# A change to a kernel

A Trainium2 kernel in Tile. Each change is traced through the code before it is run; then its result is given, and at the end why.

## The inputs

From the reference program:

~~~python
D_MODEL = 1024
BATCH = 1
SEQ = 512
DEPTH = 1
CTX_LEN = 256
GRID_W = 64
D_MIX = D_MODEL
D_ATTN = D_MIX // 2
D_CONV = D_MIX - D_ATTN
HEAD_DIM = 64
N_Q_HEADS = D_ATTN // HEAD_DIM
N_KV_HEADS = 2
GROUP = N_Q_HEADS // N_KV_HEADS
ROPE_AXIS_DIM = HEAD_DIM // 2
ROPE_THETA = 10000.0
Q_BLOCK = 128
CONV_WIDTH = 31
CONV_PAD = (CONV_WIDTH - 1) // 2
EPS = 1e-6
Q_LO, Q_HI = 0, D_ATTN
K_LO, K_HI = Q_HI, Q_HI + N_KV_HEADS * HEAD_DIM
V_LO, V_HI = K_HI, K_HI + N_KV_HEADS * HEAD_DIM
ZA_LO, ZA_HI = V_HI, V_HI + D_ATTN
GLU_LO, GLU_HI = ZA_HI, ZA_HI + 2 * D_CONV
ZC_LO, ZC_HI = GLU_HI, GLU_HI + D_CONV
D_IN = ZC_HI
DEPTH_2 = 2
BLOCK_Q = 128
LN_EPS = 1e-5
N_SB_HEADS = D_MODEL // (2 * HEAD_DIM)
N_DSA_HEADS = D_MODEL // (2 * HEAD_DIM)
N_IDX_HEADS = 4
IDX_DIM = 64
DSA_TOPK_MAX = 256
N_DIFF_HEADS = D_MODEL // (2 * HEAD_DIM)
DIFF_DIM = HEAD_DIM
D_FF = ((-(-8 * D_MODEL // 3)) + 255) // 256 * 256
SB_W = N_SB_HEADS * HEAD_DIM
DSA_W = N_DSA_HEADS * HEAD_DIM
def setup_inputs(seed=0):
    out = dict(first_inputs(seed))
    for name, value in second_inputs(seed + 1).items():
        if name != "x":
            out[name + "_2"] = value
    return out
def setup_inputs(seed=0):
    import zlib
    import numpy as np
    out = dict(_drawn_inputs(seed))
    spreads = {}
    factors = {'ctx': 3.462,
     'b_mod': 3.222,
     'norm_w': 3.027,
     'q_norm_w': 8.0,
     'k_norm_w': 8.0,
     'conv_b': 7.337,
     'conv_ln_w': 4.039,
     'conv_ln_b': 8.0,
     'b_pw': 6.151,
     'b_mod_2': 3.605,
     'lam_q1_2': 5.914,
     'lam_k1_2': 4.616,
     'lam_q2_2': 4.326,
     'lam_k2_2': 8.0,
     'subln_g_2': 23.225}
    for name, (base, spread) in spreads.items():
        noise = np.random.default_rng([zlib.crc32(name.encode()), seed]).standard_normal(out[name].shape)
        drawn = base * np.exp(spread * noise) if base else spread * noise
        out[name] = jnp.asarray(drawn.astype(out[name].dtype))
    for name, factor in factors.items():
        out[name] = (out[name] * factor).astype(out[name].dtype)
    return out
~~~

## The kernel

This version passes the check below. Parts that the changes do not touch are left out, as marked.

~~~python
import math
import numpy as np
import concourse.bacc as bacc
import concourse.bass as bass
import concourse.tile as tile
from concourse import mybir
from concourse.bass_utils import run_bass_kernel_spmd
F = mybir.dt.float32
R = mybir.dt.float32r
BF = mybir.dt.bfloat16
I32 = mybir.dt.int32
AF = mybir.ActivationFunctionType
OP = mybir.AluOpType
AX = mybir.AxisListType.X
PSUM = bass.MemoryType.PSUM
P = 128
T = 512
D = 1024
KT = D // P
CTX = 256
DFF = 2816
FT = DFF // P
CW = 31
TOPK = 128
ALPHA = 4.0 ** 0.25
NEG = -1.0e30
TWO_PI = 2.0 * math.pi
VECS = {}
def _vec_layout():
    off = 0
    for name, n in (
        ("norm_w", 8), ("b_mod", 24), ("conv_w", 4 * CW), ("conv_b", 4), ("conv_ln_w", 4), ("conv_ln_b", 4),
        ("b_pw", 4), ("q_norm_w", 1), ("k_norm_w", 1), ("c", 8), ("c_ctx", 8), ("c_2", 8), ("b_mod_2", 96),
        ("ln_mix_g", 16), ("ln_mix_b", 16), ("ln_ffn_g", 16), ("ln_ffn_b", 16), ("subln_g", 1),
        ("lam", 256), ("inv", 1),
    ):
        VECS[name] = (off, n)
        off += n
    return off
NVEC = _vec_layout()
ROPE_PERM = np.concatenate([np.arange(0, 16), np.arange(32, 48), np.arange(16, 32), np.arange(48, 64)])
SHUF = [(i + 16) % 32 for i in range(32)]
class Kern:
    def __init__(self, nc, tc, d, dbg=None):
        self.nc, self.tc, self.d, self.dbg = nc, tc, d, dbg
        self.n = 0
        self.fill = []
    def nm(self, s):
        self.n += 1
        return f"{s}_{self.n}"
    def t(self, tag, bufs, name, dt=F, shape=(P, T)):
        return self.ph.tile(list(shape), dt, tag=tag, bufs=bufs, name=self.nm(name))
    def L(self, name):
        return self.lnp.tile([P, 256], F, tag="l", name=self.nm(name))
    def H(self, name):
        return self.hp.tile([P, T], R, tag="h", name=self.nm(name))
    def S(self, name, n=8):
        return self.sml.tile([P, n], F, tag="S", name=self.nm(name))
    def C(self, name, shape, dt=F):
        return self.cst.tile(list(shape), dt, tag=name, name=name)
    def pg(self, name="g"):
        return self.psg.tile([P, T], F, tag="g", name=self.nm(name))
    def ps(self, name="s"):
        w, n = self.pcfg["s"]
        return self.pph.tile([P, w * T], F, tag="s", bufs=n, name=self.nm(name))
    def pt(self, name="t"):
        return self.pph.tile([P, T], F, tag="t", bufs=self.pcfg["t"], name=self.nm(name))
    def pm(self, name="m"):
        return self.pph.tile([P, T], F, tag="m", bufs=self.pcfg["m"], name=self.nm(name))
    def vec(self, name, i=0, n=1):
        o, _ = VECS[name]
        return self.v[:, o + i:o + i + n]
    def low(self, n=4000):
        return self.tc.high_priority(-n)
    def boost(self, n=3000):
        return self.tc.high_priority(n)
    def tick(self, n=1):
        for _ in range(n):
            if self.fill:
                self.fill.pop(0)()
    def mm(self, out, lhsT, rhs, start, stop):
        self.nc.tensor.matmul(out, lhsT, rhs, start=start, stop=stop, skip_group_check=True)
    def hi(self, out, src, eng="act"):
        if eng == "act":
            self.nc.scalar.copy(out, src)
        else:
            self.nc.vector.tensor_copy(out, src)
    def lo(self, out, src, hi, eng="dve"):
        e = self.nc.vector if eng == "dve" else self.nc.gpsimd
        e.tensor_sub(out, src, hi.bitcast(F))
    def tt(self, out, a, b, op, eng="dve"):
        e = self.nc.vector if eng == "dve" else self.nc.gpsimd
        e.tensor_tensor(out, a, b, op)
    def stt(self, out, a, s, b, op0, op1):
        self.nc.vector.scalar_tensor_tensor(out, a, s, b, op0=op0, op1=op1)
    def ts(self, out, a, s1, s2=None, op0=OP.mult, op1=None, eng="dve"):
        e = self.nc.vector if eng == "dve" else self.nc.gpsimd
        if op1 is None:
            e.tensor_scalar(out, a, s1, None, op0=op0)
        else:
            e.tensor_scalar(out, a, s1, s2, op0=op0, op1=op1)
    def act_(self, out, a, f, bias=0.0, scale=1.0, accum=None):
        kw = {} if accum is None else {"accum_out": accum}
        self.last = self.nc.scalar.activation(out, a, f, bias=bias, scale=scale, **kw)
        return self.last
    def exp_ln_tables(self):
        with self.tc.issue_after(self.last.ins):
            self.nc.scalar.preload_act_table_set("natural_log_exp_and_others")
    def dump(self, name, ap):
        if self.dbg is not None and name in self.dbg:
            self.nc.sync.dma_start(self.dbg[name], ap)
    def load_w(self, src, nel, eh="act", el="pool"):
        raw = self.wraw.tile([P, 1024], F, tag="wr", name=self.nm("wr"))
        self.nc.sync.dma_start(raw[:, :nel], src)
        wh = self.whl.tile([P, 1024], R, tag="wh", name=self.nm("wh"))
        wl = self.whl.tile([P, 1024], R, tag="wl", name=self.nm("wl"))
        with self.boost():
            self.hi(wh[:, :nel], raw[:, :nel], eh)
            self.lo(wl[:, :nel], raw[:, :nel], wh[:, :nel], el)
        return wh, wl
    def gemm(self, out, w, xs, sl, start=True, stop=True):
        wh, wl = w
        nk = len(xs)
        for i, (xh, xl) in enumerate(xs):
            a = slice(i * P, (i + 1) * P)
            self.mm(out, wh[:, a], xh[:, sl], start and i == 0, False)
            self.mm(out, wh[:, a], xl[:, sl], False, False)
            self.mm(out, wl[:, a], xh[:, sl], False, stop and i == nk - 1)
    def gemm_full(self, src, xs, sl, name="g", eh="act", el="pool"):
        p = self.pg(name)
        n = sl.stop - sl.start
        K = len(xs)
        for k0 in range(0, K, 8):
            k1 = min(K, k0 + 8)
            w = self.load_w(src[:, k0 * P:k1 * P], (k1 - k0) * P, eh, el)
            self.gemm(p[:, :n], w, xs[k0:k1], sl, start=k0 == 0, stop=k1 == K)
        self.tick()
        return p
    def gemm_v(self, src, xs, name, put):
        ws = [self.load_w(src[kh], 1024) for kh in range(2)]
        for tp in range(2):
            p = self.pg(name)
            for t in range(2):
                tok = slice((2 * tp + t) * P, (2 * tp + t + 1) * P)
                o = p[:, t * 256:(t + 1) * 256]
                for kh in range(2):
                    wh, wl = ws[kh]
                    for i in range(4):
                        xh, xl = xs[4 * kh + i]
                        b = slice(i * 256, (i + 1) * 256)
                        f, e = kh == 0 and i == 0, kh == 1 and i == 3
                        self.mm(o, xh[:, tok], wh[:, b], f, False)
                        self.mm(o, xl[:, tok], wh[:, b], False, False)
                        self.mm(o, xh[:, tok], wl[:, b], False, e)
            with self.boost():
                put(tp, p)
            self.tick()
    def setup(self):
        nc, d = self.nc, self.d
        self.v = self.C("vec", [P, NVEC])
        nc.sync.dma_start(self.v, d["vec"])
        self.ident = self.C("ident", [P, P])
        nc.sync.dma_start(self.ident, d["ident"])
        self.identb = self.C("identb", [P, P], BF)
        nc.vector.tensor_copy(self.identb, self.ident)
        self.ones = self.C("ones", [P, P])
# ... lines 167 to 220 left out
        self.act_(self.c2, sn, AF.Sin, bias=self.halfpi, scale=-1.0)
    def silu_col(self, cols, st):
        self.nc.vector.memset(st, 0.0)
        for i, c in enumerate(cols):
            self.act_(st[:, :, i], c, AF.Silu)
        return st
    def mod_round(self, src, st, nch, bias, out, raws=(("wm", 2, 1024),)):
# ... lines 228 to 258 left out
        return [(lambda k=k, j2=j2: step(k, j2)) for k in range(KT) for j2 in range(0, nch, 2)] + [end]
    def mods2(self, l, raw):
        m = self.C(f"mod2_{l}", [P, 48])
        rounds = []
# ... lines 263 to 265 left out
            def plus(r=r):
                for i in ((8,), (16,), (32, 40))[r]:
                    self.ts(m[:, i:i + 8], m[:, i:i + 8], 1.0, None, OP.add)
# ... lines 269 to 271 left out
    def rstd(self, out, src, eps, scale, t, newton=True):
        epst = {1e-6: self.eps6, 1e-5: self.eps5}[eps]
        self.act_(t, src, AF.Ln, bias=epst, scale=scale)
        self.act_(out, t, AF.Exp, scale=-0.5)
        if newton:
            self.stt(t, out, -0.5 * scale, out, OP.mult, OP.mult)
            self.stt(t, src, eps / scale, t, OP.add, OP.mult)
            self.stt(out, t, 1.5, out, OP.add, OP.mult)
    def block1(self, x):
        nc, d = self.nc, self.d
        ALL = slice(0, T)
# ... lines 283 to 325 left out
        for i in range(2):
            self.stt(A1[i], m1[i][:, 8:16], 1.0, nw, OP.add, OP.mult)
        def norm_split(src, w, a, b, oh, ol, eng, el):
            t = gt("un")
            if eng == "act":
                self.act_(t[:, :w], src, AF.Identity, bias=b, scale=a)
            else:
                self.ts(t[:, :w], src, a, b, OP.mult, OP.add)
            self.hi(oh, t[:, :w], "dve")
            self.lo(ol, t[:, :w], oh, el)
# ... lines 336 to 350 left out
        gate = m1[0][:, 16:24]
        r2, md = self.mods2(0, [[("qst", 4, T)]] * 3)
        self.fill = self.mod_round(d["w_mod"][:, :, 2048:3072], st, 2, self.vec("b_mod", 16, 8), [gate], [("qst", 4, T)]) + r2[0]
        W = d["w_in1"]
# ... lines 355 to 360 left out
        def head_norm(p, wcol, n, pool=None):
            sq = gt("hsq")
            self.act_(sq[:, :n], p, AF.Square)
            pp = (pool or self.pt)("hss")
            self.mm(pp[:, :n], self.blk, sq[:, :n], True, True)
            rs = gt("hrs")
            self.rstd(rs[:, :n], pp[:, :n], 1e-6, 1.0 / 64, sq[:, :n])
            self.stt(rs[:, :n], p, wcol, rs[:, :n], OP.mult, OP.mult)
            return rs
        KX = [[self.t("kv", 9, "kxh", R), self.t("kv", 9, "kxl", R)] for j in range(2)]
        KC = [self.t("kv", 9, "kc", R) for j in range(2)]
        KC = [[t[:, 0:CTX], t[:, CTX:T]] for t in KC]
        V = [self.t("kv", 9, "V", R) for j in range(3)]
        def vslot(i, j):
            return V[i // 2][:, (i % 2) * 256 + j * 128:(i % 2) * 256 + (j + 1) * 128]
        def put_kv(kn, n, dst):
            for j in range(2):
                a = slice(64 * j, 64 * j + 64)
                o = slice(64 - 64 * j, 128 - 64 * j)
                kh, kl = dst[j]
                self.hi(kh[a], kn[a, :n], "act")
                self.hi(kh[o], kn[a, :n], "dve")
                self.lo(kl[a], kn[a, :n], kh[a], "dve")
                self.lo(kl[o], kn[a, :n], kh[a], "dve")
        def put_v(p, n, i0):
            vs = gt("vs")
            self.act_(vs[:, :n], p, AF.Copy, scale=0.5)
            t = self.pt("vt")
            for i in range(n // P):
                nc.tensor.transpose(t[:, i * P:(i + 1) * P], vs[:, i * P:(i + 1) * P], self.ident)
            for i in range(n // P):
                dst = V[(i0 + i) // 2][:, ((i0 + i) % 2) * 256:((i0 + i) % 2 + 1) * 256].rearrange("p (j h e) -> p j h e", j=2, h=2)
                s = t[:, i * P:(i + 1) * P].rearrange("p (j e) -> p j e", j=2)
                self.hi(dst[:, :, 0, :], s, "act")
                self.lo(dst[:, :, 1, :], s, dst[:, :, 0, :], "dve")
# ... lines 396 to 407 left out
        cat = [None] * 8
        zs = [None] * 4
        gl = [None] * 4
        cv = [None] * 4
        def silu2(p, tag, bufs, name):
            t = self.t(tag, bufs, name)
            self.act_(t, p, AF.Tanh, scale=0.5)
            self.stt(t, t, 1.0, p, OP.add, OP.mult)
            return t
        def glu(i):
            pb = self.gemm_full(W[14 + i], u, ALL, "gb")
            sg = self.t("cvt", 1, "sg")
            with self.boost():
                self.act_(sg, pb, AF.Tanh, scale=0.5)
            pa = self.gemm_full(W[10 + i], u, ALL, "ga")
            gl[i] = self.t("gl", 4, "glu")
            with self.boost():
                self.stt(gl[i], sg, 1.0, pa, OP.add, OP.mult)
# ... lines 426 to 452 left out
        def attend(m):
            oh, ol = self.t("cat", 8, "cath", R), self.t("cat", 8, "catl", R)
            for hh in range(2):
                stq = qst[2 * m + hh]
                j = (2 * m + hh) // 4
                o = None
                for half in range(2):
                    pr = self.attend_probs(stq, half, KX[j], KC[j])
                    pts = []
                    for k2 in range(3):
                        t = self.pt("pt")
                        for kt in (2 * k2, 2 * k2 + 1):
                            for qt in range(2):
                                c = (kt % 2) * 256 + qt * P
                                nc.tensor.transpose(t[:, c:c + P], pr[qt][:, kt * P:(kt + 1) * P], self.ident)
                        ph, pl = self.t("pt", 8, "ph", R), self.t("pt", 8, "pl", R)
                        self.hi(ph, t, "act")
                        self.lo(pl, t, ph, "dve")
                        pts.append((ph, pl))
                    if o is None:
                        o = self.pt("o1")
                    oo = o[:, half * 256:(half + 1) * 256]
                    for kt in range(6):
                        c = slice((kt % 2) * 256, (kt % 2 + 1) * 256)
                        ph, pl = pts[kt // 2]
                        self.mm(oo, vslot(kt, j), ph[:, c], kt == 0, False)
                        self.mm(oo, vslot(kt, j), pl[:, c], False, kt == 5)
                self.head_out(o, hh, oh, ol, zs[m])
            cat[m] = (oh, ol)
        glu(0)
        with self.low():
            conv(0)
        self.tick(8)
        wk = self.load_w(W[4], 1024)
        p = self.pg("kc")
        self.gemm(p[:, :CTX], wk, uc, slice(0, CTX))
        put_kv(head_norm(p[:, :CTX], self.vec("k_norm_w"), CTX), CTX, KC)
        p = self.pg("kx")
        self.gemm(p, wk, u, ALL)
        kr = head_norm(p, self.vec("k_norm_w"), T)
        self.rope(kr, self.c1, self.s1, kr, gt)
        put_kv(kr, T, KX)
        wv = self.load_w(W[5], 1024)
        p = self.pg("vc")
        self.gemm(p[:, :CTX], wv, uc, slice(0, CTX))
        put_v(p[:, :CTX], CTX, 4)
        p = self.pg("vx")
        self.gemm(p, wv, u, ALL)
        put_v(p, T, 0)
        self.tick(100)
        query_gate(0)
        for m in range(4):
            attend(m)
            if m < 3:
                glu(m + 1)
                with self.low():
                    (conv_pool if m + 1 == 2 else conv)(m + 1)
                query_gate(m + 1)
        zc = [silu2(self.gemm_full(W[18 + i], u, ALL, "zc"), "gl", 4, "zcs") for i in range(4)]
        self.tick(100)
        self.fill = r2[1] + r2[2]
        for m in range(KT):
            p = self.pg("ya")
            self.gemm(p, self.load_w(d["w_out"][m][:, 0:512], 512), cat[:4], ALL)
            self.stt(x[m], p, gate[:, m:m + 1], x[m], OP.mult, OP.add)
            self.tick(2)
        with self.boost():
            for sl in (slice(0, 256), slice(256, 512)):
                sm = self.L("lsum")
                for i in range(4):
                    self.ln_sum(sm, cv, i, sl)
                self.ln_core(cv, sl, 1e-6, sm, 512)
            yl = []
            for i in range(4):
                self.ts(cv[i], cv[i], self.vec("conv_ln_w", i), self.vec("conv_ln_b", i), OP.mult, OP.add)
                sl = silu2(cv[i], "gt", 4, "ys")
                h, l = self.t("pt", 8, "yh", R), self.t("pt", 8, "yl", R)
                self.hi(h, sl, "dve")
                self.lo(l, sl, h, "pool")
                yl.append((h, l))
        for i in range(4):
            pw = self.gemm_full(d["w_pw"][i], yl, ALL, "pw")
            y = zc[i]
            self.stt(y, pw, bpw2[:, i:i + 1], y, OP.add, OP.mult)
            h, l = self.t("kv", 9, "cath", R), self.t("kv", 9, "catl", R)
            self.act_(h, y, AF.Copy, scale=0.25)
            self.stt(l, y, 0.25, h.bitcast(F), OP.mult, OP.subtract)
            cat[4 + i] = (h, l)
            self.tick(2)
        return cat, gate, md
    def attend_probs(self, stq, half, kx, kc):
        nc = self.nc
        sc = None
        sx = []
        for qt in range(2):
            qs = stq[:, (2 * half + qt) * P:(2 * half + qt + 1) * P]
            s = self.ps("s1")
            self.mm(s, qs, kx[0], True, False)
            self.mm(s, qs, kx[1], False, True)
            sx.append(s)
        sc = self.ps("s1c")
        for qt in range(2):
            qs = stq[:, (2 * half + qt) * P:(2 * half + qt + 1) * P]
# ... lines 556 to 574 left out
    def rope(self, src, c, s, out, tm):
        sh = tm("sh")
        self.nc.vector.stream_shuffle(sh, src, SHUF)
        self.tt(out, src, c, OP.mult, "pool")
        self.tt(sh, sh, s, OP.mult, "dve")
        self.tt(out, out, sh, OP.add, "pool")
    def rope_psum(self, p, scale, tm):
        out = tm("rp")
        with self.boost():
            self.act_(out, p, AF.Copy, scale=scale)
        self.rope(out, self.c2, self.s2, out, tm)
        return out
    def split_stack(self, src, bufs):
        t1, t2 = self.t("qst", bufs, "qa", R), self.t("qst", bufs, "qb", R)
        self.hi(t1[0:64], src[0:64], "act")
        self.hi(t2[64:128], src[64:128], "act")
        self.lo(t1[64:128], src[0:64], t1[0:64], "dve")
        self.lo(t2[0:64], src[64:128], t2[64:128], "dve")
        return t1, t2
    def softmax(self, s, e, n):
        nc = self.nc
        m = self.S("m")
        nc.vector.tensor_reduce(m[:, 0:1], s, axis=AX, op=OP.max, negate=True)
        self.act_(e[:, :n], s, AF.Exp, bias=m[:, 0:1], accum=m[:, 1:2])
        nc.vector.reciprocal(m[:, 2:3], m[:, 1:2])
        self.ts(e[:, :n], e[:, :n], m[:, 2:3], 1.0, OP.mult, OP.mult, "pool")
        return e
    def head_out(self, o, hh, oh, ol, zs=None):
        nc = self.nc
        a = slice(64 * hh, 64 * hh + 64)
        f = self.t("o", 2, "of")
        b = slice(64 - 64 * hh, 128 - 64 * hh)
        nc.scalar.copy(f[b], o[64:128])
        self.tt(f[a], o[0:64], f[b], OP.add)
        if zs is not None:
            self.tt(f[a], f[a], zs[a], OP.mult, "pool")
        self.hi(oh[a], f[a], "act")
        self.lo(ol[a], f[a], oh[a], "dve")
    def ln_sum(self, sm, r, i, sl):
        if i == 1:
            self.tt(sm, r[0][:, sl], r[1][:, sl], OP.add)
        elif i > 1:
            self.tt(sm, sm, r[i][:, sl], OP.add)
    def ln_core(self, r, sl, eps, sm, n):
        nt = len(r)
        p = self.pt("lmean")
        self.mm(p[:, 0:256], self.nmean[n], sm, True, True)
        q = p[:, 256:512]
        acc = [None, None]
        for i in range(nt):
            self.tt(r[i][:, sl], r[i][:, sl], p[:, 0:256], OP.add)
            sq = self.L("lsq")
            self.act_(sq, r[i][:, sl], AF.Square)
            j = i % 2
            if acc[j] is None:
                acc[j] = sq
            else:
                self.tt(acc[j], acc[j], sq, OP.add)
        for j in range(2):
            self.mm(q, self.ones, acc[j], j == 0, j == 1)
        rs = self.L("lrs")
        self.rstd(rs, q, eps, 1.0 / n, sm)
        for i in range(nt):
            self.tt(r[i][:, sl], r[i][:, sl], rs, OP.mult)
    def hsplit(self, src, a, b, oh, ol, tm, el="pool"):
        h = tm("h")
        self.act_(h, src, AF.Identity, bias=b, scale=a)
        self.hi(oh, h, "dve")
        self.lo(ol, h, oh, el)
    def affine(self, name, g, b, sc, sh):
        a, c = self.C(name + "a", [P, 8]), self.C(name + "c", [P, 8])
        self.tt(a, g, sc, OP.mult)
        self.tt(c, b, sc, OP.mult)
        self.tt(c, c, sh, OP.add)
        return a, c
    def even(self, h):
        nc, d = self.nc, self.d
        ALL = slice(0, T)
        W = d["w_even"]
        gt = lambda n, dt=F: self.t("gt", 5, n, dt)
        kk = self.rope_psum(self.gemm_full(W[12], h, ALL, "kk"), 1.0, gt)
        KD = [self.t("kd", 5, "kdh", R), self.t("kd", 5, "kdl", R)]
        KI = [self.t("kd", 5, "kih", R), self.t("kd", 5, "kil", R)]
        for (kh, kl), a, o in ((KD, slice(0, 64), slice(64, 128)), (KI, slice(64, 128), slice(0, 64))):
# ... lines 659 to 669 left out
        VD = self.t("kd", 5, "vd", R)
# ... lines 671 to 677 left out
        for m in range(2):
            qi += list(self.split_stack(self.rope_psum(self.gemm_full(W[13 + m], h, ALL, "qi"), 0.125, gt), 4))
        mask = [self.m_qk]
        for qt in range(1, 4):
            n = (qt + 1) * P
            acc = self.t("sc", 3, "sc")
            for hh in range(4):
                s = self.ps("ix")
                qs = qi[hh][:, qt * P:(qt + 1) * P]
                self.mm(s[:, :n], qs, KI[0][:, :n], True, False)
                self.mm(s[:, :n], qs, KI[1][:, :n], False, True)
                if hh == 0:
                    self.ts(acc[:, :n], s[:, :n], 0.0, wix[:, qt, hh:hh + 1], OP.max, OP.mult)
                else:
                    rl = self.t("at", 12, "rl")
                    self.act_(rl[:, :n], s[:, :n], AF.Relu)
                    self.stt(acc[:, :n], rl[:, :n], wix[:, qt, hh:hh + 1], acc[:, :n], OP.mult, OP.add)
            with self.low(1500):
                nc.gpsimd.affine_select(acc[:, :n], acc[:, :n], [[-1, n]], OP.is_ge, -3.0e38, base=qt * P, channel_multiplier=1)
                for r in range(TOPK // 8):
                    m8 = self.sml.tile([P, 8], F, tag="m8", name=self.nm("m8"))
# ... lines 699 to 701 left out
                self.ts(mk[:, :n], acc[:, :n], -3.2e38, NEG, OP.is_gt, OP.mult)
            mask.append(mk)
        cat = [None] * 8
        VS = [[None] * 2 for t in range(4)]
        def vsb(c):
            for t in range(4):
                VS[t][c] = self.t("vs", 8, "vsb", R)
            def put(tp, p):
                for t in range(2):
                    dst = VS[2 * tp + t][c].rearrange("p (j h e) -> p j h e", j=4, h=2)
                    s = p[:, t * 256:(t + 1) * 256].rearrange("p (j e) -> p j e", j=4)
                    self.hi(dst[:, :, 0, :], s, "act")
                    self.lo(dst[:, :, 1, :], s, dst[:, :, 0, :], "dve")
            self.gemm_v(d["w_even_v"][c], h, "vsb", put)
        def sbqk(m):
            p = self.gemm_full(W[m], h, ALL, "sq")
            q = gt("sq")
            qh, ql = self.t("sbq", 6, "qh", R), self.t("sbq", 6, "ql", R)
            with self.boost():
                self.act_(q, p, AF.Copy, scale=0.125)
                self.hi(qh, q, "dve")
                self.lo(ql, q, qh, "pool")
            p = self.gemm_full(W[4 + m], h, ALL, "sk")
            kh, kl = self.t("sbq", 6, "kh", R), self.t("sbq", 6, "kl", R)
            with self.boost():
                self.hi(kh, p, "act")
                self.lo(kl, p, kh, "dve")
            return qh, ql, kh, kl
        def sb(m, qk):
            qh, ql, kh, kl = qk
            oh, ol = self.t("cat", 8, "cath", R), self.t("cat", 8, "catl", R)
            at_ = lambda n, dt=F: self.t("at", 12, n, dt)
            zs = []
            for hh in range(2):
                a = slice(64 * hh, 64 * hh + 64)
                al = (self.ps, self.pt)[hh]
                z0, z1, z2 = al("z"), al("z"), al("z")
                at = [(z0, 0, 512, True), (z1, 0, 384, True), (z2, 0, 256, True), (z1, 384, 128, False)]
                for kt in range(4):
                    zz, c0, w, first = at[kt]
                    ks = slice(kt * P, (kt + 1) * P)
                    o = zz[:, c0:c0 + w]
                    self.mm(o, kh[a, ks], qh[a, kt * P:], first, False)
                    self.mm(o, kh[a, ks], ql[a, kt * P:], False, False)
                    self.mm(o, kl[a, ks], qh[a, kt * P:], False, False)
                    self.mm(o[:, 0:P], self.identb, self.m_kq, False, True)
                zs.append(((z0, z1, z2), at))
            spat = [(0, 0), (1, 0), (2, 0), (1, 384)]
            sps = []
            for hh in range(2):
                z, at = zs[hh]
                parts = [(z[0], 512), (z[1], 512), (z[2][:, 0:256], 256)]
                sph, spl = [], []
# ... lines 755 to 797 left out
        def dsaq(m):
            return self.split_stack(self.rope_psum(self.gemm_full(W[8 + m], h, ALL, "dq"), 0.125, gt), 4)
        def dsa(m, st):
            oh, ol = self.t("vs", 8, "cath", R), self.t("vs", 8, "catl", R)
            for hh in range(2):
# ... lines 803 to 821 left out
                o = self.pt("o2")
                for kt, (ph, pl) in enumerate(pts):
                    w = slice(kt * P, T)
                    self.mm(o[:, w], VD[:, kt * P:(kt + 1) * P], ph[:, w], kt == 0, False)
                    self.mm(o[:, w], VD[:, kt * P:(kt + 1) * P], pl[:, w], False, kt == 3)
                self.head_out(o, hh, oh, ol)
            cat[4 + m] = (oh, ol)
        qk = sbqk(0)
        vsb(0)
        for m in range(4):
            sb(m, qk)
            if m == 1:
                vsb(1)
            if m < 3:
                qk = sbqk(m + 1)
        for m in range(4):
            dsa(m, dsaq(m))
        return cat
    def odd(self, h):
        nc, d = self.nc, self.d
        ALL = slice(0, T)
        W = d["w_odd"]
        gt = lambda n, dt=F: self.t("gt", 5, n, dt)
        lam_init = 0.8 - 0.6 * math.exp(-0.3)
        lm = gt("lm")
        lv = self.vec("lam", 0, 256).rearrange("p (i e) -> p i e", i=4)
        s = self.S("lam")
        for i in range(2):
            self.tt(lm[:, 64 * i:64 * i + 64], lv[:, 2 * i, :], lv[:, 2 * i + 1, :], OP.mult)
            nc.vector.tensor_reduce(s[:, i:i + 1], lm[:, 64 * i:64 * i + 64], axis=AX, op=OP.add)
        self.act_(s[:, 2:4], s[:, 0:2], AF.Exp)
        lam = self.C("lamv", [P, 1])
        self.tt(lam, s[:, 2:3], s[:, 3:4], OP.subtract)
        self.ts(lam, lam, lam_init, None, OP.add)
        sg = self.C("sg", [P, 1])
        self.ts(sg, self.vec("subln_g"), 1.0 - lam_init)
        cat = []
        def vdf(c):
            VV = [[self.t("vv", 8, "vh", R), self.t("vv", 8, "vl", R)] for _ in range(2)]
            def put(tp, p):
                self.hi(VV[tp][0], p, "act")
                self.lo(VV[tp][1], p, VV[tp][0], "dve")
            self.gemm_v(d["w_odd_v"][c], h, "vdf", put)
            return VV
        def qkp(hd):
            qk = []
            for i, sc in ((0, 0.125), (8, 1.0)):
                r = self.rope_psum(self.gemm_full(W[i + hd], h, ALL, "fq"), sc, gt)
                a, b = self.t("fqk", 8, "fh", R), self.t("fqk", 8, "fl", R)
                self.hi(a, r, "act")
                self.lo(b, r, a, "dve")
                qk += [a, b]
            return qk
        def attend(hd, qk, VV):
            qh, ql, kh_, kl_ = qk
            ar = []
            for qt in range(4):
                n = (qt + 1) * P
                qs = slice(qt * P, (qt + 1) * P)
                s2 = self.ps("sd")
                for c in range(2):
                    a = slice(64 * c, 64 * c + 64)
                    o = s2[:, c * T:c * T + n]
                    self.mm(o, qh[a, qs], kh_[a, :n], True, False)
                    self.mm(o, qh[a, qs], kl_[a, :n], False, False)
                    self.mm(o, ql[a, qs], kh_[a, :n], False, False)
                    self.mm(o[:, qt * P:], self.identb, self.m_qk, False, True)
                m = self.S("dm")
                nc.vector.tensor_reduce(m[:, 0:2], s2.rearrange("p (c n) -> p c n", c=2)[:, :, :n], axis=AX, op=OP.max, negate=True)
                e0, e1 = self.t("p", 6, "e0"), self.t("p", 6, "e1")
                self.act_(e0[:, :n], s2[:, :n], AF.Exp, bias=m[:, 0:1], accum=m[:, 2:3])
                self.act_(e1[:, :n], s2[:, T:T + n], AF.Exp, bias=m[:, 1:2], accum=m[:, 3:4])
                nc.vector.reciprocal(m[:, 4:6], m[:, 2:4])
                self.tt(m[:, 6:7], m[:, 5:6], lam, OP.mult)
                self.ts(e1[:, :n], e1[:, :n], m[:, 6:7], 1.0, OP.mult, OP.mult, "pool")
                self.stt(e0[:, :n], e0[:, :n], m[:, 4:5], e1[:, :n], OP.mult, OP.subtract)
                ar.append(e0)
            pts = []
            for kt in range(4):
                t = self.pt("pt")
                for qt in range(kt, 4):
                    nc.tensor.transpose(t[:, qt * P:(qt + 1) * P], ar[qt][:, kt * P:(kt + 1) * P], self.ident)
                ph, pl = self.t("pt", 8, "ph", R), self.t("pt", 8, "pl", R)
                w = slice(kt * P, T)
                self.hi(ph[:, w], t[:, w], "act")
                self.lo(pl[:, w], t[:, w], ph[:, w], "dve")
                pts.append((ph, pl))
            o = self.pt("od")
            for kt, (ph, pl) in enumerate(pts):
                w = slice(kt * P, T)
                vb = slice((kt % 2) * 256 + (hd % 2) * P, (kt % 2) * 256 + (hd % 2 + 1) * P)
                vh, vl = VV[kt // 2][0][:, vb], VV[kt // 2][1][:, vb]
                self.mm(o[:, w], vh, ph[:, w], kt == 0, False)
                self.mm(o[:, w], vh, pl[:, w], False, False)
                self.mm(o[:, w], vl, ph[:, w], False, kt == 3)
            sq = self.t("o", 3, "osq")
            self.act_(sq, o, AF.Square)
            pss = self.pt("oss")
            self.mm(pss, self.ones, sq, True, True)
            rs = self.t("o", 3, "ors")
            self.rstd(rs, pss, 1e-5, 1.0 / P, sq, newton=False)
            self.stt(rs, o, sg, rs, OP.mult, OP.mult)
            oh, ol = self.t("cat", 16, "cath", R), self.t("cat", 16, "catl", R)
            self.hi(oh, rs, "act")
            self.lo(ol, rs, oh, "pool")
            cat.append((oh, ol))
        VV = vdf(0)
        qk = qkp(0)
        for hd in range(8):
            V0, q0 = VV, qk
            attend(hd, q0, V0)
            if hd % 2 == 1 and hd < 7:
                VV = vdf((hd + 1) // 2)
            if hd < 7:
                qk = qkp(hd + 1)
        return cat
    def out_ln(self, src, xs, gcol, xa, consume):
        nm = 8
        H = [slice(0, 256), slice(256, 512)]
        split = 2 if len(xs) == 8 else 5
        sm = [self.L("lsum") for _ in H]
        for m in range(split):
            p = self.gemm_full(src[m], xs, slice(0, T), "y")
            self.stt(xa[m], p, gcol[:, m:m + 1], xa[m], OP.mult, OP.add)
            for k in range(2):
                self.ln_sum(sm[k], xa, m, H[k])
        for k, hf in enumerate(H):
            for m in range(split, nm):
                p = self.gemm_full(src[m], xs, hf, "y", el=("dve", "pool")[m % 2])
                self.stt(xa[m][:, hf], p[:, :256], gcol[:, m:m + 1], xa[m][:, hf], OP.mult, OP.add)
                self.ln_sum(sm[k], xa, m, hf)
            self.ln_core(xa, hf, 1e-5, sm[k], D)
            consume(xa, hf)
    def ffn(self, l, h, xa, gf, consume):
        d = self.d
        ALL = slice(0, T)
        a = []
        for m in range(FT):
            pg = self.gemm_full(d["w_gu"][l][2 * m], h, ALL, "fg")
            pu = self.gemm_full(d["w_gu"][l][2 * m + 1], h, ALL, "fu")
            s = self.t("fs", 2, "fs")
            silu = self.act_(s, pg, AF.Silu)
            self.tt(s, pu, s, OP.mult)
            ah, al = self.t("a", 44, "ah", R), self.t("a", 44, "al", R)
            self.hi(ah, s, "act")
            self.lo(al, s, ah, "dve")
            a.append((ah, al))
        self.last = silu
        self.exp_ln_tables()
        self.tick(100)
        self.out_ln(d["w_down"][l], a, gf, xa, consume)
    def build(self, out):
        nc, tc, d = self.nc, self.tc, self.d
        from contextlib import ExitStack, contextmanager
        with ExitStack() as es:
            def pool(name, bufs, **kw):
                return es.enter_context(tc.tile_pool(name=name, bufs=bufs, **kw))
            self.cst = pool("cst", 1)
            xp = pool("xp", 1)
            self.hp = pool("hp", 16)
            self.sml = pool("sml", 8)
            self.lnp = pool("lnp", 8)
            self.wraw = pool("wraw", 3)
            self.whl = pool("whl", 2)
            self.psg = pool("psg", 2, space=PSUM)
            @contextmanager
            def phase(n, **cfg):
                with tc.tile_pool(name=n, bufs=1, reuse_waits="tile") as self.ph:
                    with tc.tile_pool(name=n + "p", bufs=1, space=PSUM, reuse_waits="tile") as self.pph:
                        self.pcfg = cfg
                        yield
            self.setup()
            x = [xp.tile([P, T], F, tag=f"x{k}", name=f"x{k}") for k in range(KT)]
            with phase("b1", s=(1, 3), t=3):
                cat, gate, md0 = self.block1(x)
                for i in range(8):
                    self.dump(f"cat1h{i}", cat[i][0].bitcast(F))
                md = [md0, None]
                h = [(self.H("hh"), self.H("hl")) for _ in range(KT)]
                for m in range(KT):
                    p = self.pg("yc")
                    self.gemm(p, self.load_w(d["w_out"][m][:, 512:1024], 512), cat[4:], slice(0, T))
                    self.stt(x[m], p, gate[:, m:m + 1], x[m], OP.mult, OP.add)
                    self.hsplit(x[m], md0["sc_m"][:, m:m + 1], md0["sh_m"][:, m:m + 1], h[m][0], h[m][1],
                                lambda n: self.t("gt", 4, n), ("dve", "pool")[m % 2])
                    self.dump(f"x1_{m}", x[m])
                    self.dump(f"h0_{m}", h[m][0].bitcast(F))
                    self.ts(x[m], x[m], ALPHA)
                    self.tick(3)
                self.tick(100)
            for l in range(2):
                mm = md[l]
                with phase(f"mix{l}", **(dict(s=(1, 3), t=3) if l == 0 else dict(s=(2, 2), t=2))):
                    if l == 0:
                        self.exp_ln_tables()
                        cat = self.even(h)
                        wo = d["w_out_even"]
                    else:
                        cat = self.odd(h)
                        wo = d["w_out_odd"]
                    for i in range(8):
                        self.dump(f"cat_{l}_{i}", cat[i][0].bitcast(F))
                    gm, bm = self.vec("ln_mix_g", 8 * l, 8), self.vec("ln_mix_b", 8 * l, 8)
                    ha, hc = self.affine(f"mx{l}", gm, bm, mm["sc_f"], mm["sh_f"])
                    ga, ba = self.C(f"gma{l}", [P, 8]), self.C(f"bma{l}", [P, 8])
                    self.ts(ga, gm, ALPHA)
                    self.ts(ba, bm, ALPHA)
                    h = []
                    def consume(r, hf, h=h, ha=ha, hc=hc, ga=ga, ba=ba):
                        if not h:
                            h.extend((self.H("hh"), self.H("hl")) for _ in range(KT))
                        for m in range(KT):
                            self.hsplit(r[m][:, hf], ha[:, m:m + 1], hc[:, m:m + 1], h[m][0][:, hf], h[m][1][:, hf], self.L, ("dve", "pool")[m % 2])
                        for m in range(KT):
                            self.ts(r[m][:, hf], r[m][:, hf], ga[:, m:m + 1], ba[:, m:m + 1], OP.mult, OP.add, "pool")
                    self.out_ln(wo, cat, mm["g_m"], x, consume)
                gf, bf_ = self.vec("ln_ffn_g", 8 * l, 8), self.vec("ln_ffn_b", 8 * l, 8)
                with phase(f"ffn{l}", m=2, t=2):
                    if l == 0:
                        rr, md[1] = self.mods2(1, [[("wm", 2, 1024)]] * 3)
                        self.fill = rr[0] + rr[1] + rr[2]
                        h2 = []
                        def consume2(r, hf):
                            if not h2:
                                h2.extend((self.H("hh"), self.H("hl")) for _ in range(KT))
                            for m in range(KT):
                                self.hsplit(r[m][:, hf], ha2[:, m:m + 1], hc2[:, m:m + 1], h2[m][0][:, hf], h2[m][1][:, hf], self.L, ("dve", "pool")[m % 2])
                            for m in range(KT):
                                self.ts(r[m][:, hf], r[m][:, hf], ga2[:, m:m + 1], ba2[:, m:m + 1], OP.mult, OP.add, "pool")
                        out_ln = self.out_ln
                        def late(*a):
                            nonlocal ha2, hc2
                            self.tick(100)
                            ha2, hc2 = self.affine("ff", gf, bf_, md[1]["sc_m"], md[1]["sh_m"])
                            self.ts(ga2, gf, ALPHA)
                            self.ts(ba2, bf_, ALPHA)
                            out_ln(*a)
                        ha2 = hc2 = None
                        ga2, ba2 = self.C("gfa", [P, 8]), self.C("bfa", [P, 8])
                        self.out_ln = late
                        self.ffn(0, h, x, mm["g_f"], consume2)
                        self.out_ln = out_ln
                        h = h2
                    else:
                        def consume3(r, hf):
                            for m in range(KT):
                                o = self.L("out")
                                self.act_(o, r[m][:, hf], AF.Identity, bias=bf_[:, m:m + 1], scale=gf[:, m:m + 1])
                                nc.sync.dma_start(out[m][:, hf], o)
                        self.ffn(1, h, x, mm["g_f"], consume3)
def _tiles(W, cols, K):
    n = len(cols) // P
    a = W if len(cols) == W.shape[1] and (np.asarray(cols) == np.arange(W.shape[1])).all() else W[:, cols]
    return np.ascontiguousarray(a.reshape(K // P, P, n, P).transpose(2, 1, 0, 3)).reshape(n, P, K)
def _vtiles(W):
    c = W.shape[1] // 256
    return np.ascontiguousarray(W.reshape(2, 4, P, c, 256).transpose(3, 0, 2, 1, 4)).reshape(c, 2, P, 1024)
def _rope_cols(start, heads):
    return np.concatenate([start + 64 * i + ROPE_PERM for i in range(heads)])
def layout(inputs):
# ... lines 1082 to 1084 left out
    vec = {
# ... lines 1086 to 1088 left out
        "b_pw": col(g["b_pw"][0]), "q_norm_w": np.tile(g["q_norm_w"][0], 2)[:, None],
        "k_norm_w": np.tile(g["k_norm_w"][0], 2)[:, None], "c": col(g["c"][0]), "c_ctx": col(g["c_ctx"]),
# ... lines 1091 to 1097 left out
    d_of = np.tile(ROPE_PERM, 2)
# ... lines 1099 to 1120 left out
    a["w_out"] = _tiles(g["w_out"][0], np.arange(1024), D)
# ... lines 1122 to 1127 left out
    a["w_even_v"] = _vtiles(We[:, 1024:1536])
# ... lines 1129 to 1131 left out
    a["w_odd_v"] = _vtiles(Wo[:, 2048:3072])
# ... lines 1133 to 1137 left out
def build_nc(arrays, dbg_names=()):
    nc = bacc.Bacc("TRN2", target_bir_lowering=False, num_devices=1)
    d = {n: nc.dram_tensor(n, v.shape, mybir.dt.from_np(v.dtype), kind="ExternalInput").ap() for n, v in arrays.items()}
    out = nc.dram_tensor("out", (KT, P, T), F, kind="ExternalOutput").ap()
    dbg = {n: nc.dram_tensor("dbg_" + n, (P, T), F, kind="ExternalOutput").ap() for n in dbg_names}
    with tile.TileContext(nc, schedule_with_timeline_sim=True) as tc:
        Kern(nc, tc, d, dbg).build(out)
    return nc
def kernel(**inputs):
    arrays = layout(inputs)
    nc = build_nc(arrays)
    r = run_bass_kernel_spmd(nc, [arrays], core_ids=[0])
    o = np.asarray(r.results[0]["out"]).reshape(D, T)
    return np.ascontiguousarray(o.T).reshape(1, T, D)
~~~

## The check

Each version is built for the chip and then run in the instruction-level simulator with its race detector on. The run must end, and the outputs must be finite and agree with the reference within bounds. A version can fail by a data race, a semaphore race, a deadlock, NaN or inf, wrong values, a read of memory that it has not written, or a refusal by the build. The simulator fills memory that was never written with NaN and refuses most reads of bytes that still belong to an earlier tile. Tile gives a tile its slot at its first write; tiles of one tag take their slots in the order in which the code first writes them, while other ready work may be reordered; a deadlock over slots is found when the kernel is built.

## Change 1, to the kernel above

~~~diff
--- before.py
+++ after.py
@@ -40,6 +40,12 @@
 NVEC = _vec_layout()
 ROPE_PERM = np.concatenate([np.arange(0, 16), np.arange(32, 48), np.arange(16, 32), np.arange(48, 64)])
 SHUF = [(i + 16) % 32 for i in range(32)]
+class Weight:
+    def __init__(self, w, hs, ls):
+        self.w, self.hs, self.ls = w, hs, ls
+    def hl(self, a, n):
+        i, o = divmod(a, self.w)
+        return self.hs[i][:, o:o + n], self.ls[i][:, o:o + n]
 class Kern:
     def __init__(self, nc, tc, d, dbg=None):
         self.nc, self.tc, self.d, self.dbg = nc, tc, d, dbg
@@ -109,23 +115,32 @@
     def dump(self, name, ap):
         if self.dbg is not None and name in self.dbg:
             self.nc.sync.dma_start(self.dbg[name], ap)
-    def load_w(self, src, nel, eh="act", el="pool"):
+    def load_w(self, src, nel, eh="act", el="pool", keep=None):
         raw = self.wraw.tile([P, 1024], F, tag="wr", name=self.nm("wr"))
         self.nc.sync.dma_start(raw[:, :nel], src)
-        wh = self.whl.tile([P, 1024], R, tag="wh", name=self.nm("wh"))
-        wl = self.whl.tile([P, 1024], R, tag="wl", name=self.nm("wl"))
+        if keep is None:
+            wh = self.whl.tile([P, 1024], R, tag="wh", name=self.nm("wh"))
+            wl = self.whl.tile([P, 1024], R, tag="wl", name=self.nm("wl"))
+            w = Weight(1024, [wh[:, :nel]], [wl[:, :nel]])
+        else:
+            tag, bufs = keep
+            w = Weight(512, [], [])
+            for o in range(0, nel, 512):
+                w.hs.append(self.t(tag, bufs, "kh", R))
+                w.ls.append(self.t(tag, bufs, "kl", R))
         with self.boost():
-            self.hi(wh[:, :nel], raw[:, :nel], eh)
-            self.lo(wl[:, :nel], raw[:, :nel], wh[:, :nel], el)
-        return wh, wl
+            for i, (h, l) in enumerate(zip(w.hs, w.ls)):
+                r = raw[:, i * w.w:min(nel, (i + 1) * w.w)]
+                self.hi(h, r, eh)
+                self.lo(l, r, h, el)
+        return w
     def gemm(self, out, w, xs, sl, start=True, stop=True):
-        wh, wl = w
         nk = len(xs)
         for i, (xh, xl) in enumerate(xs):
-            a = slice(i * P, (i + 1) * P)
-            self.mm(out, wh[:, a], xh[:, sl], start and i == 0, False)
-            self.mm(out, wh[:, a], xl[:, sl], False, False)
-            self.mm(out, wl[:, a], xh[:, sl], False, stop and i == nk - 1)
+            wh, wl = w.hl(i * P, P)
+            self.mm(out, wh, xh[:, sl], start and i == 0, False)
+            self.mm(out, wh, xl[:, sl], False, False)
+            self.mm(out, wl, xh[:, sl], False, stop and i == nk - 1)
     def gemm_full(self, src, xs, sl, name="g", eh="act", el="pool"):
         p = self.pg(name)
         n = sl.stop - sl.start
@@ -136,22 +151,22 @@
             self.gemm(p[:, :n], w, xs[k0:k1], sl, start=k0 == 0, stop=k1 == K)
         self.tick()
         return p
-    def gemm_v(self, src, xs, name, put):
-        ws = [self.load_w(src[kh], 1024) for kh in range(2)]
-        for tp in range(2):
+    def load_v(self, src, keep=None):
+        return [self.load_w(src[kh], 1024, keep=keep) for kh in range(2)]
+    def gemm_v(self, ws, xs, name, put, halves=(0, 1)):
+        for tp in halves:
             p = self.pg(name)
             for t in range(2):
                 tok = slice((2 * tp + t) * P, (2 * tp + t + 1) * P)
                 o = p[:, t * 256:(t + 1) * 256]
                 for kh in range(2):
-                    wh, wl = ws[kh]
                     for i in range(4):
+                        wh, wl = ws[kh].hl(i * 256, 256)
                         xh, xl = xs[4 * kh + i]
-                        b = slice(i * 256, (i + 1) * 256)
                         f, e = kh == 0 and i == 0, kh == 1 and i == 3
-                        self.mm(o, xh[:, tok], wh[:, b], f, False)
-                        self.mm(o, xl[:, tok], wh[:, b], False, False)
-                        self.mm(o, xh[:, tok], wl[:, b], False, e)
+                        self.mm(o, xh[:, tok], wh, f, False)
+                        self.mm(o, xl[:, tok], wh, False, False)
+                        self.mm(o, xh[:, tok], wl, False, e)
             with self.boost():
                 put(tp, p)
             self.tick()
@@ -511,11 +526,7 @@
         zc = [silu2(self.gemm_full(W[18 + i], u, ALL, "zc"), "gl", 4, "zcs") for i in range(4)]
         self.tick(100)
         self.fill = r2[1] + r2[2]
-        for m in range(KT):
-            p = self.pg("ya")
-            self.gemm(p, self.load_w(d["w_out"][m][:, 0:512], 512), cat[:4], ALL)
-            self.stt(x[m], p, gate[:, m:m + 1], x[m], OP.mult, OP.add)
-            self.tick(2)
+        self.out_half(d["w_out"], cat, gate, x, 0)
         with self.boost():
             for sl in (slice(0, 256), slice(256, 512)):
                 sm = self.L("lsum")
@@ -712,7 +723,7 @@
                     s = p[:, t * 256:(t + 1) * 256].rearrange("p (j e) -> p j e", j=4)
                     self.hi(dst[:, :, 0, :], s, "act")
                     self.lo(dst[:, :, 1, :], s, dst[:, :, 0, :], "dve")
-            self.gemm_v(d["w_even_v"][c], h, "vsb", put)
+            self.gemm_v(self.load_v(d["w_even_v"][c]), h, "vsb", put)
         def sbqk(m):
             p = self.gemm_full(W[m], h, ALL, "sq")
             q = gt("sq")
@@ -856,13 +867,14 @@
         sg = self.C("sg", [P, 1])
         self.ts(sg, self.vec("subln_g"), 1.0 - lam_init)
         cat = []
-        def vdf(c):
+        def vdf(c, keep=None):
             VV = [[self.t("vv", 8, "vh", R), self.t("vv", 8, "vl", R)] for _ in range(2)]
             def put(tp, p):
                 self.hi(VV[tp][0], p, "act")
                 self.lo(VV[tp][1], p, VV[tp][0], "dve")
-            self.gemm_v(d["w_odd_v"][c], h, "vdf", put)
-            return VV
+            ws = self.load_v(d["w_odd_v"][c], keep)
+            todo = [lambda hf=hf: self.gemm_v(ws, h, "vdf", put, (hf,)) for hf in range(2)]
+            return VV, todo
         def qkp(hd):
             qk = []
             for i, sc in ((0, 0.125), (8, 1.0)):
@@ -925,48 +937,85 @@
             self.hi(oh, rs, "act")
             self.lo(ol, rs, oh, "pool")
             cat.append((oh, ol))
-        VV = vdf(0)
+        (VV, a), (V1, b) = vdf(0, ("cat", 16)), vdf(1, ("cat", 16))
+        for f in (a[0], b[0], a[1], b[1]):
+            f()
         qk = qkp(0)
         for hd in range(8):
             V0, q0 = VV, qk
             attend(hd, q0, V0)
-            if hd % 2 == 1 and hd < 7:
-                VV = vdf((hd + 1) // 2)
+            if hd == 1:
+                VV = V1
+            elif hd % 2 == 1 and hd < 7:
+                VV, a = vdf((hd + 1) // 2)
+                for f in a:
+                    f()
             if hd < 7:
                 qk = qkp(hd + 1)
         return cat
+    HALVES = [slice(0, 256), slice(256, 512)]
     def out_ln(self, src, xs, gcol, xa, consume):
         nm = 8
-        H = [slice(0, 256), slice(256, 512)]
-        split = 2 if len(xs) == 8 else 5
-        sm = [self.L("lsum") for _ in H]
+        split = 5
+        sm = [self.L("lsum") for _ in self.HALVES]
         for m in range(split):
             p = self.gemm_full(src[m], xs, slice(0, T), "y")
             self.stt(xa[m], p, gcol[:, m:m + 1], xa[m], OP.mult, OP.add)
             for k in range(2):
-                self.ln_sum(sm[k], xa, m, H[k])
-        for k, hf in enumerate(H):
+                self.ln_sum(sm[k], xa, m, self.HALVES[k])
+        for k, hf in enumerate(self.HALVES):
             for m in range(split, nm):
                 p = self.gemm_full(src[m], xs, hf, "y", el=("dve", "pool")[m % 2])
                 self.stt(xa[m][:, hf], p[:, :256], gcol[:, m:m + 1], xa[m][:, hf], OP.mult, OP.add)
                 self.ln_sum(sm[k], xa, m, hf)
             self.ln_core(xa, hf, 1e-5, sm[k], D)
             consume(xa, hf)
+    def out_half(self, src, xs, gcol, xa, k0):
+        for m in range(8):
+            p = self.pg("ya")
+            self.gemm(p, self.load_w(src[m][:, k0 * P:(k0 + 4) * P], 512), xs[k0:k0 + 4], slice(0, T))
+            self.stt(xa[m], p, gcol[:, m:m + 1], xa[m], OP.mult, OP.add)
+            self.tick(2)
+    def out_half_ln(self, src, xs, gcol, xa, k0, keep, consume):
+        ws = []
+        for k, hf in enumerate(self.HALVES):
+            sm = self.L("lsum")
+            for m in range(8):
+                if k == 0:
+                    ws.append(self.load_w(src[m][:, k0 * P:(k0 + 4) * P], 512, el=("dve", "pool")[m % 2], keep=keep[m % 2]))
+                p = self.pg("yb")
+                self.gemm(p[:, :256], ws[m], xs[k0:k0 + 4], hf)
+                self.stt(xa[m][:, hf], p[:, :256], gcol[:, m:m + 1], xa[m][:, hf], OP.mult, OP.add)
+                self.ln_sum(sm, xa, m, hf)
+            self.ln_core(xa, hf, 1e-5, sm, D)
+            consume(xa, hf)
     def ffn(self, l, h, xa, gf, consume):
         d = self.d
         ALL = slice(0, T)
         a = []
-        for m in range(FT):
+        def unit(pg, pu, n, ah, al):
+            s = self.t("fs", 2, "fs")[:, :n]
+            self.silu = self.act_(s, pg[:, :n], AF.Silu)
+            self.tt(s, pu[:, :n], s, OP.mult)
+            self.hi(ah, s, "act")
+            self.lo(al, s, ah, "dve")
+        J = 4
+        ws = [[self.load_w(d["w_gu"][l][2 * m + i], 1024, el=("dve", "pool")[i], keep=("a", 44)) for i in range(2)] for m in range(J)]
+        a = [(self.t("a", 44, "ah", R), self.t("a", 44, "al", R)) for m in range(J)]
+        for hf in self.HALVES:
+            for m in range(J):
+                ps = []
+                for i in range(2):
+                    p = self.pg(("fg", "fu")[i])
+                    self.gemm(p[:, :256], ws[m][i], h, hf)
+                    ps.append(p)
+                unit(ps[0], ps[1], 256, a[m][0][:, hf], a[m][1][:, hf])
+        for m in range(J, FT):
             pg = self.gemm_full(d["w_gu"][l][2 * m], h, ALL, "fg")
             pu = self.gemm_full(d["w_gu"][l][2 * m + 1], h, ALL, "fu")
-            s = self.t("fs", 2, "fs")
-            silu = self.act_(s, pg, AF.Silu)
-            self.tt(s, pu, s, OP.mult)
-            ah, al = self.t("a", 44, "ah", R), self.t("a", 44, "al", R)
-            self.hi(ah, s, "act")
-            self.lo(al, s, ah, "dve")
-            a.append((ah, al))
-        self.last = silu
+            a.append((self.t("a", 44, "ah", R), self.t("a", 44, "al", R)))
+            unit(pg, pu, T, a[m][0], a[m][1])
+        self.last = self.silu
         self.exp_ln_tables()
         self.tick(100)
         self.out_ln(d["w_down"][l], a, gf, xa, consume)
@@ -1034,7 +1083,8 @@
                             self.hsplit(r[m][:, hf], ha[:, m:m + 1], hc[:, m:m + 1], h[m][0][:, hf], h[m][1][:, hf], self.L, ("dve", "pool")[m % 2])
                         for m in range(KT):
                             self.ts(r[m][:, hf], r[m][:, hf], ga[:, m:m + 1], ba[:, m:m + 1], OP.mult, OP.add, "pool")
-                    self.out_ln(wo, cat, mm["g_m"], x, consume)
+                    self.out_half(wo, cat, mm["g_m"], x, 0)
+                    self.out_half_ln(wo, cat, mm["g_m"], x, 4, (("at", 12), ("sbq", 6)) if l == 0 else (("fqk", 8), ("vv", 8)), consume)
                 gf, bf_ = self.vec("ln_ffn_g", 8 * l, 8), self.vec("ln_ffn_b", 8 * l, 8)
                 with phase(f"ffn{l}", m=2, t=2):
                     if l == 0:
~~~

### Trace

1. The diff, hunk by hunk.
- `Weight` added: a list of high and low tiles with width `w`, sliced by `hl(a, n)`.
- `load_w` gains `keep`; without it tags `wh`/`wl` in `whl` (2 slots each), with it 512-wide phase tiles of a named tag.
- `gemm` takes operands from `w.hl(i * P, P)`.
- `gemm_v` split into `load_v` and a per-half run; tag `g` in PSUM (2 slots).
- `block1`: the `ya` loop becomes `out_half`.
- `even`: `vsb` passes `self.load_v(...)`.
- `odd`: `vdf` returns tiles plus two closures; weights for c = 0 and 1 live in `("cat", 16)`; values in `("vv", 8)`.
- `out_ln`: `split` fixed at 5.
- `out_half_ln`: eight kept weights per phase, tags chosen by `m % 2`.
- `ffn`: first 4 units by halves, weights in `("a", 44)`.
- `build`: mix phases call `out_half` and `out_half_ln` with `(("at", 12), ("sbq", 6))` or `(("fqk", 8), ("vv", 8))`.

2. `Weight` indexing. Unkept: `w` is 1024, so `hl(7*128, 128)` gives divmod(896, 1024) = (0, 896), in range for nel = 1024. For nel = 512 the last call is `hl(384, 128)`, within `wh[:, :512]`. For `w_down`, K = 22, the last chunk has nel = 768 and the last call is `hl(640, 128)`. Kept: `w` is 512; `hl(512, 128)` gives (1, 0) and `hl(896, 128)` gives (1, 384). In `gemm_v` the steps are 0, 256, 512, 768, giving (0,0), (0,256), (1,0), (1,256). No slice crosses a tile. The split loop reads `raw[:, i * w.w:min(nel, (i + 1) * w.w)]`, which for kept 1024 is 0:512 and 512:1024, matching the tile width.

3. `out_half` in `block1`. Arguments are `d["w_out"], cat, gate, x, 0`; `xs[0:4]` are the four attended pairs, set by `cat[m] = (oh, ol)`. The source columns are 0:512, as in the removed loop, and `tick(2)` is kept. The instructions are the same.

4. `odd` weights in `cat`. Each `load_w` of 1024 makes two high and two low tiles; `load_v` makes 8; two calls make 16. The tag has 16 slots. Their readers are the closures `a[0], b[0], a[1], b[1]`, all issued before `attend(0)`, and those closures write only `vv` tiles and `g`. The head's `cath` tiles come later and wait on matmuls that need none of them. Can the `vv` tag run out? VV takes 4 and V1 takes 4: 8 of 8. At hd = 3 `vdf(2)` takes 4; V0's last reader is `attend(1)`, already issued. At hd = 5 `vdf(3)` takes V1's slots, last read in `attend(3)`. At hd = 1 the assignment `VV = V1` serves heads 2 and 3. The counts close.

5. `ffn` with tag `a`. Four units with two weights of 4 tiles each give 32 slots. The four `a` pairs bring 40. Unit m = 4 and m = 5 bring 44. Unit 6 needs two slots from the 32 weight slots, whose last readers are the half-1 matmuls of units 0 to 3, issued earlier. Those matmuls wait on `g` banks drained by `unit`, whose outputs go to already held tiles. Eighteen later units need 36 slots: 4 free plus 32 released. Exact fit. The `fs` tile is sliced `[:, :n]` with n = 256 or 512; the writes to `a[m][0][:, hf]` cover both halves before `out_ln` reads.

6. `out_half_ln` in the odd phase. Each call has nel = 512, and `for o in range(0, nel, 512)` runs once: one `kh`, one `kl`. Even m = 0, 2, 4, 6 take 8 `fqk` tiles; odd m = 1, 3, 5, 7 take 8 `vv` tiles. Slots are 8 and 8. All are held until the second trip over `HALVES`, which reads `ws[m]` again. The earlier holders end with `attend(7)`. This fits exactly.

7. `out_half_ln` in the even phase, with `(("at", 12), ("sbq", 6))`. First trip, k = 0: m = 0 takes `at` 2, m = 1 takes `sbq` 2, m = 2 `at` 4, m = 3 `sbq` 4, m = 4 `at` 6, m = 5 `sbq` 6, m = 6 `at` 8, m = 7 asks for `sbq` tiles 7 and 8. The tag has 6 slots. Prior users `qh, ql, kh, kl` end with `sb(3)`, so all 6 are available at the start, and all 6 are then held by `ws[1]`, `ws[3]`, `ws[5]`.

8. Can m = 7 get a slot from `ws[1]` in time? The release of a tile depends on all its accessors. `ws[1]` is read at k = 0 by `self.gemm(p[:, :256], ws[m], xs[k0:k0 + 4], hf)` and again by the same line at k = 1, m = 1, because the load is under `if k == 0`. So the slot frees only after the second-half matmuls of m = 1. `ws[3]` and `ws[5]` free later still, at k = 1, m = 3 and m = 5.

9. Could the scheduler move the k = 1, m = 1 gemm ahead of k = 0, m = 7? Both write a tile from `self.pg("yb")`, tag `g`. First writes in one tag follow code order: k = 0 m = 7, then k = 1 m = 0, then k = 1 m = 1. The first write of the k = 0 m = 7 bank is a matmul reading `ws[7]`'s high tile, which has no slot. So the k = 1 m = 1 bank cannot be first written. Separately, the data path gives the same order: `self.ln_core(xa, hf, ...)` for k = 0 needs m = 7's sum, though k = 1's gemm does not depend on it. The tag order alone closes the cycle: `ws[7]` waits for `ws[1]`, `ws[1]` waits for k = 1 m = 1, which waits for k = 0 m = 7, which reads `ws[7]`.

10. Does the count of bufs really stay 6? `keep` is unpacked by `tag, bufs = keep` and passed to `self.t(tag, bufs, ...)`; `sbqk` also states `self.t("sbq", 6, ...)`. Nothing printed raises it. The `at` side, 8 of 12, has no trouble.

11. Remaining places. `ln_sum` starts writing `sm` at m = 1 from `r[0]` and `r[1]`, both updated for `hf` by then. The `el` choice "dve" for SBUF operands is legal. The left-out lines of `query_gate`, `conv`, `dsa` and the middle of `even` may call `load_w`; they are not seen and carry no weight here.

12. Weighing. Every other tag count fits, two of them exactly. The `sbq` tag in the layer-0 mix phase needs 8 tiles alive at once in 6 slots, and the order of tag `g` rules out any schedule that frees one. This is certain on every schedule and found while building, before any value is computed. The forecast is a deadlock over slots.

Verdict before the run: it deadlocks (chance of passing: 3 in 100).

### Result

The version deadlocked.

~~~text
DeadlockException: Deadlock detected!
Tile kh_1549_6671 (needed by I-6673, InstTensorCopy from kernel.py::91) is waiting for a slot of tag 'sbq' of pool 'mix0' (bufs=6); all of that tag's slots are held by kh_1525_6545, kh_1533_6587, kh_1541_6629, kl_1526_6546, kl_1534_6588, kl_1542_6630.
Tile wr_1623_7033 (needed by I-7034, InstDMACopy from kernel.py::120) is waiting for a slot of tag 'wr' of pool 'wraw' (bufs=3); all of that tag's slots are held by wr_1548_6669, wr_1613_7013, wr_1618_7023.
If the tiles on a line above must be live at the same time, raise bufs= for their tag or give some of them another tag.
  line 1198, in kernel: nc = build_nc(arrays)
  line 1193, in build_nc: with tile.TileContext(nc, schedule_with_timeline_sim=True) as tc:
~~~

## Trying a fix

Steps 7 to 9 found this: `kh_1549` is the high tile of m = 7, and the six holders, `kh_`/`kl_` 1525/1526, 1533/1534 and 1541/1542, are the odd pairs m = 1, 3, 5. A repair can place the 16 kept tiles within `at` 12 and `sbq` 6, without disturbing the odd phase.

~~~diff
--- before.py
+++ after.py
@@ -983,5 +983,5 @@
             for m in range(8):
                 if k == 0:
-                    ws.append(self.load_w(src[m][:, k0 * P:(k0 + 4) * P], 512, el=("dve", "pool")[m % 2], keep=keep[m % 2]))
+                    ws.append(self.load_w(src[m][:, k0 * P:(k0 + 4) * P], 512, el=("dve", "pool")[m % 2], keep=keep[m % len(keep)]))
                 p = self.pg("yb")
                 self.gemm(p[:, :256], ws[m], xs[k0:k0 + 4], hf)
@@ -1085,5 +1085,5 @@
                             self.ts(r[m][:, hf], r[m][:, hf], ga[:, m:m + 1], ba[:, m:m + 1], OP.mult, OP.add, "pool")
                     self.out_half(wo, cat, mm["g_m"], x, 0)
-                    self.out_half_ln(wo, cat, mm["g_m"], x, 4, (("at", 12), ("sbq", 6)) if l == 0 else (("fqk", 8), ("vv", 8)), consume)
+                    self.out_half_ln(wo, cat, mm["g_m"], x, 4, (("at", 12), ("sbq", 6), ("at", 12)) if l == 0 else (("fqk", 8), ("vv", 8)), consume)
                 gf, bf_ = self.vec("ln_ffn_g", 8 * l, 8), self.vec("ln_ffn_b", 8 * l, 8)
                 with phase(f"ffn{l}", m=2, t=2):
~~~

With a cycle of three, m = 1, 4, 7 take 6 `sbq` tiles and m = 0, 2, 3, 5, 6 take 10 of the 12 `at` slots, so all eight weights stay live through both halves. The odd phase keeps its cycle of two and 8 plus 8. No slot is added, so the space total is unchanged. The remaining risk is a later fault that the deadlock hid, in the odd phase or the feed-forward by halves, whose counts close on paper. Chance of passing: 86 in 100.

The patched version passed the check.

The build now ends and the check passes; the patched version was not run on a chip. The patch cures the fault: all eight weights stay live through both halves, by placement alone, and no part of the change is given up. The run bears out the forecast's 10 `at` and 6 `sbq` tiles, and no later fault showed. That enough `at` slots come free of their earlier users rests partly on left-out lines of `even`; the run shows that they do. It does not test alone the odd phase's hunk or `ffn` by halves. No other printed place needs mending.

## Why change 1 failed

The rule that decides the case is that a tile keeps its slot until its last access, here a read, has run, and that tiles of one tag are first written in code order, so no schedule can bring the freeing read forward. The check's text states the order, and the message confirms the held slots.

Before the change `out_ln` loaded a weight in `gemm_full` for each product, through the rotating `wh` and `wl` slots: once for all tokens for m below `split`, and from `split` on anew for each half. No weight had to live from one half to the next.

On a chip. The build stops while the instructions are being ordered, so no program exists and nothing reaches a chip.

The trace in hindsight. The forecast was right. Steps 7 to 9 decided it.

Step 5's count holds: 32 + 8 + 2 + 2 = 44, and 4 free plus 32 released slots serve the 36 tiles of 18 units.

Two remarks are false, though the verdict rests on neither. Step 12 says that two tags fit exactly; by steps 4 to 6 four do: `cat` with 16, `vv` with 8, `fqk` with 8 and `a` with 44. Step 9 says that the data path gives the same order, but, as its own last clause admits, the gemm of k = 1 does not depend on the first half's `ln_core`; the tag order alone decides.

Step 11 set aside left-out lines without resting on them. The patched version bears out the counts for `cat`, `vv`, `fqk` and `a`, whose allocation it leaves as it was.

To carry over. When weight tiles loaded in a first pass are read again in a second, count all tiles of each tag alive between the passes, per phase, against that tag's `bufs`; one tag split that fits one phase may not fit another.
